# Memory cross-attention: a deeper software pipeline over the four heads, with PSUM pair groups renumbered to match

A Trainium2 kernel in raw Bass, reviewed for correctness before it was run.

## The reference

~~~python
import numpy as np
import jax
import jax.numpy as jnp
from jax import lax
D_MODEL = 1024
BATCH = 1
SEQ = 512
DEPTH = 4
CHUNK = 64
N_MIXERS = 3
N_A = (DEPTH + 2) // 3
N_B = (DEPTH + 1) // 3
N_C = DEPTH // 3
EPS = 1e-6
ROPE_THETA = 500000.0
GM_BLOCK = 128
GM_HID = 2 * D_MODEL
GM_GROUPS = 8
SSD_D_INNER = 2 * D_MODEL
SSD_HEAD_DIM = 64
SSD_HEADS = SSD_D_INNER // SSD_HEAD_DIM
SSD_GROUPS = 8
SSD_STATE = 128
SSD_CONV = 4
SSD_CHUNK = 128
SSD_CONV_CH = SSD_D_INNER + 2 * SSD_GROUPS * SSD_STATE
SSD_IN = SSD_D_INNER + SSD_CONV_CH + SSD_HEADS
DSA_HEADS = 16
DSA_KV_HEADS = 4
DSA_HEAD_DIM = 64
DSA_IDX_HEADS = 8
DSA_IDX_DIM = 64
DSA_TOPK_MAX = 256
DSA_QBLOCK = 128
DSA_Q_W = DSA_HEADS * DSA_HEAD_DIM
DSA_KV_W = DSA_KV_HEADS * DSA_HEAD_DIM
DSA_QI_W = DSA_IDX_HEADS * DSA_IDX_DIM
DSA_IN = DSA_Q_W + 2 * DSA_KV_W + DSA_QI_W + DSA_IDX_DIM + DSA_IDX_HEADS
MEM_LEN = 256
XA_HEADS = 4
XA_HEAD_DIM = 128
XA_W = XA_HEADS * XA_HEAD_DIM
FFN_HID = 4 * D_MODEL
kernel_name = 'hybrid_chunk_causal_encoder'
def rms_norm(x, gain):
    x32 = x.astype(jnp.float32)
    y = x32 * lax.rsqrt(jnp.mean(x32 * x32, axis=-1, keepdims=True) + EPS)
    return y.astype(x.dtype) * gain
def rope_partial(x, positions):
    rot = x.shape[-1] // 4
    half = rot // 2
    inv_freq = ROPE_THETA ** (-jnp.arange(half, dtype=jnp.float32) / half)
    ang = positions.astype(jnp.float32)[..., None] * inv_freq
    cos = jnp.cos(ang)[:, :, None, :]
    sin = jnp.sin(ang)[:, :, None, :]
    xr = x[..., :rot].astype(jnp.float32)
    x1, x2 = xr[..., :half], xr[..., half:]
    r = jnp.concatenate([x1 * cos - x2 * sin, x2 * cos + x1 * sin], axis=-1).astype(x.dtype)
    return jnp.concatenate([r, x[..., rot:]], axis=-1)
def gmlp_mixer(h, w_in, v_norm, w_s, b_s, w_out):
    B_, S_, _ = h.shape
    uv = jax.nn.gelu(h @ w_in)
    u, v = uv[..., :GM_HID], uv[..., GM_HID:]
    v = rms_norm(v, v_norm)
    nb = S_ // GM_BLOCK
    v = v.reshape(B_, nb, GM_BLOCK, GM_GROUPS, GM_HID // GM_GROUPS)
    t = jnp.arange(GM_BLOCK)
    mask = (t[None, :] // CHUNK) <= (t[:, None] // CHUNK)
    ws = jnp.where(mask[None], w_s, 0)
    v = jnp.einsum('gts,bnsgc->bntgc', ws, v) + jnp.transpose(b_s)[None, None, :, :, None]
    v = v.reshape(B_, S_, GM_HID)
    return (u * v) @ w_out
def causal_dwconv(x, w, b):
    K = w.shape[0]
    y = lax.conv_general_dilated(x, w[:, None, :], window_strides=(1,), padding=[(K - 1, 0)],
                                 dimension_numbers=('NWC', 'WIO', 'NWC'),
                                 feature_group_count=x.shape[-1])
    return y + b
def ssd_mixer(h, w_in, conv_w, conv_b, dt_bias, a_log, d_skip, out_norm, w_out):
    B_, S_, _ = h.shape
    G, N, H, P, Q = SSD_GROUPS, SSD_STATE, SSD_HEADS, SSD_HEAD_DIM, SSD_CHUNK
    R = H // G
    nc = S_ // Q
    f32 = jnp.float32
    zxbcdt = h @ w_in
    z = zxbcdt[..., :SSD_D_INNER]
    xbc = zxbcdt[..., SSD_D_INNER:SSD_D_INNER + SSD_CONV_CH]
    dt = zxbcdt[..., SSD_D_INNER + SSD_CONV_CH:]
    xbc = jax.nn.silu(causal_dwconv(xbc, conv_w, conv_b))
    xs = xbc[..., :SSD_D_INNER]
    Bm = xbc[..., SSD_D_INNER:SSD_D_INNER + G * N]
    Cm = xbc[..., SSD_D_INNER + G * N:]
    dt = jax.nn.softplus((dt + dt_bias).astype(f32))
    A = -jnp.exp(a_log.astype(f32))
    xc = xs.reshape(B_, nc, Q, G, R, P).astype(f32)
    Bc = Bm.reshape(B_, nc, Q, G, N).astype(f32)
    Cc = Cm.reshape(B_, nc, Q, G, N).astype(f32)
    dtc = dt.reshape(B_, nc, Q, G, R)
    a_cum = jnp.cumsum(dtc * A.reshape(G, R), axis=2)
    xdt = xc * dtc[..., None]
    a_t = jnp.moveaxis(a_cum, 2, -1)
    tq = jnp.arange(Q)
    causal = tq[:, None] >= tq[None, :]
    seg = a_t[..., :, None] - a_t[..., None, :]
    L = jnp.exp(jnp.where(causal, seg, -jnp.inf))
    cb = jnp.einsum('bclgn,bcsgn->bcgls', Cc, Bc)
    y_diag = jnp.einsum('bcgrls,bcsgrp->bclgrp', L * cb[:, :, :, None], xdt)
    decay_states = jnp.exp(a_cum[:, :, -1:] - a_cum)
    states = jnp.einsum('bclgn,bclgrp->bcgrpn', Bc, xdt * decay_states[..., None])
    chunk_decay = jnp.exp(a_cum[:, :, -1])
    def step(carry, inp):
        st, dec = inp
        return carry * dec[..., None, None] + st, carry
    init = jnp.zeros((B_, G, R, P, N), f32)
    _, prev = lax.scan(step, init, (jnp.moveaxis(states, 1, 0), jnp.moveaxis(chunk_decay, 1, 0)))
    prev = jnp.moveaxis(prev, 0, 1)
    y_off = jnp.einsum('bclgn,bcgrpn->bclgrp', Cc, prev) * jnp.exp(a_cum)[..., None]
    y = y_diag + y_off + xc * d_skip.astype(f32).reshape(G, R)[..., None]
    y = y.reshape(B_, S_, SSD_D_INNER)
    g = (y * jax.nn.silu(z.astype(f32))).reshape(B_, S_, G, SSD_D_INNER // G)
    g = g * lax.rsqrt(jnp.mean(g * g, axis=-1, keepdims=True) + EPS)
    y = g.reshape(B_, S_, SSD_D_INNER).astype(h.dtype) * out_norm
    return y @ w_out
def dsa_mixer(h, positions, w_in, q_norm, k_norm, kidx_norm, w_out):
    B_, S_, _ = h.shape
    H, KVH, Dh, HI, DI = DSA_HEADS, DSA_KV_HEADS, DSA_HEAD_DIM, DSA_IDX_HEADS, DSA_IDX_DIM
    R = H // KVH
    f32 = jnp.float32
    o1 = DSA_Q_W
    o2 = o1 + DSA_KV_W
    o3 = o2 + DSA_KV_W
    o4 = o3 + DSA_QI_W
    o5 = o4 + DI
    proj = h @ w_in
    q = rope_partial(rms_norm(proj[..., :o1].reshape(B_, S_, H, Dh), q_norm), positions)
    k = rope_partial(rms_norm(proj[..., o1:o2].reshape(B_, S_, KVH, Dh), k_norm), positions)
    v = proj[..., o2:o3].reshape(B_, S_, KVH, Dh)
    qi = rope_partial(proj[..., o3:o4].reshape(B_, S_, HI, DI), positions)
    ki = rope_partial(rms_norm(proj[..., o4:o5], kidx_norm)[:, :, None, :], positions)[:, :, 0, :]
    wi = proj[..., o5:].astype(f32) * (HI ** -0.5 * DI ** -0.5)
    kv = jnp.concatenate([k, v], axis=-1)
    topk = min(DSA_TOPK_MAX, S_ // 4)
    nb = S_ // DSA_QBLOCK
    key_chunk = jnp.arange(S_) // CHUNK
    def to_blocks(a):
        return jnp.moveaxis(a.reshape(B_, nb, DSA_QBLOCK, *a.shape[2:]), 1, 0)
    def block_fn(args):
        qb, qib, wib, start = args
        q_chunk = (start + jnp.arange(DSA_QBLOCK)) // CHUNK
        admissible = key_chunk[None, :] <= q_chunk[:, None]
        logits = jnp.einsum('bqhd,bsd->bqhs', qib, ki)
        score = jnp.einsum('bqh,bqhs->bqs', wib, jax.nn.relu(logits).astype(f32))
        score = jnp.where(admissible[None], score, -jnp.inf)
        top_score, idx = lax.top_k(score, topk)
        valid = jnp.isfinite(top_score)
        kv_sel = jax.vmap(lambda kv_b, i_b: kv_b[i_b])(kv, idx)
        k_sel, v_sel = kv_sel[..., :Dh], kv_sel[..., Dh:]
        qg = qb.reshape(B_, DSA_QBLOCK, KVH, R, Dh)
        s = jnp.einsum('bqgrd,bqkgd->bqgrk', qg, k_sel).astype(f32) * (Dh ** -0.5)
        s = jnp.where(valid[:, :, None, None, :], s, -jnp.inf)
        p = jax.nn.softmax(s, axis=-1).astype(v_sel.dtype)
        o = jnp.einsum('bqgrk,bqkgd->bqgrd', p, v_sel)
        return o.reshape(B_, DSA_QBLOCK, H * Dh)
    starts = jnp.arange(nb, dtype=jnp.int32) * DSA_QBLOCK
    out = lax.map(block_fn, (to_blocks(q), to_blocks(qi), to_blocks(wi), starts))
    out = jnp.moveaxis(out, 0, 1).reshape(B_, S_, H * Dh)
    return out @ w_out
def memory_xattn(h, mem_n, w_q, w_kv, q_norm, k_norm, w_out):
    B_, S_, _ = h.shape
    M = mem_n.shape[1]
    q = rms_norm((h @ w_q).reshape(B_, S_, XA_HEADS, XA_HEAD_DIM), q_norm)
    kvm = mem_n @ w_kv
    k = rms_norm(kvm[..., :XA_W].reshape(B_, M, XA_HEADS, XA_HEAD_DIM), k_norm)
    v = kvm[..., XA_W:].reshape(B_, M, XA_HEADS, XA_HEAD_DIM)
    s = jnp.einsum('bshd,bmhd->bhsm', q, k).astype(jnp.float32) * (XA_HEAD_DIM ** -0.5)
    p = jax.nn.softmax(s, axis=-1).astype(v.dtype)
    o = jnp.einsum('bhsm,bmhd->bshd', p, v).reshape(B_, S_, XA_W)
    return o @ w_out
def sqrelu_ffn(h, w_up, w_down):
    return jnp.square(jax.nn.relu(h @ w_up)) @ w_down
def setup_inputs(seed: int = 0) -> dict:
    key = jax.random.key(seed)
    ks = jax.random.split(key, 32)
    f32 = jnp.float32
    def nrm(k, shape, scale):
        return jax.random.normal(k, shape, f32) * scale
    def gain(k, shape):
        return 1.0 + 0.02 * jax.random.normal(k, shape, f32)
    x = nrm(ks[0], (BATCH, SEQ, D_MODEL), 1.0)
    mem = nrm(ks[1], (BATCH, MEM_LEN, D_MODEL), 1.0)
    start = jax.random.randint(ks[2], (BATCH,), 0, 512, dtype=jnp.int32) * CHUNK
    positions = start[:, None] + jnp.arange(SEQ, dtype=jnp.int32)[None, :]
    dt0 = jnp.exp(jax.random.uniform(ks[12], (N_B, SSD_HEADS), f32, float(np.log(1e-3)), float(np.log(1e-1))))
    dt_bias = dt0 + jnp.log(-jnp.expm1(-dt0))
    a_log = jnp.log(jax.random.uniform(ks[13], (N_B, SSD_HEADS), f32, 1.0, 16.0))
    return {
        'x': x,
        'mem': mem,
        'positions': positions,
        'norm_mix': gain(ks[3], (DEPTH, D_MODEL)),
        'gm_w_in': nrm(ks[4], (N_A, D_MODEL, 2 * GM_HID), D_MODEL ** -0.5),
        'gm_v_norm': gain(ks[5], (N_A, GM_HID)),
        'gm_w_s': nrm(ks[6], (N_A, GM_GROUPS, GM_BLOCK, GM_BLOCK), GM_BLOCK ** -0.5),
        'gm_b_s': gain(ks[7], (N_A, GM_GROUPS, GM_BLOCK)),
        'gm_w_out': nrm(ks[8], (N_A, GM_HID, D_MODEL), GM_HID ** -0.5),
        'ssd_w_in': nrm(ks[9], (N_B, D_MODEL, SSD_IN), D_MODEL ** -0.5),
        'ssd_conv_w': nrm(ks[10], (N_B, SSD_CONV, SSD_CONV_CH), SSD_CONV ** -0.5),
        'ssd_conv_b': nrm(ks[11], (N_B, SSD_CONV_CH), 0.02),
        'ssd_dt_bias': dt_bias,
        'ssd_a_log': a_log,
        'ssd_d': gain(ks[14], (N_B, SSD_HEADS)),
        'ssd_out_norm': gain(ks[15], (N_B, SSD_D_INNER)),
        'ssd_w_out': nrm(ks[16], (N_B, SSD_D_INNER, D_MODEL), SSD_D_INNER ** -0.5),
        'dsa_w_in': nrm(ks[17], (N_C, D_MODEL, DSA_IN), D_MODEL ** -0.5),
        'dsa_q_norm': gain(ks[18], (N_C, DSA_HEAD_DIM)),
        'dsa_k_norm': gain(ks[19], (N_C, DSA_HEAD_DIM)),
        'dsa_kidx_norm': gain(ks[20], (N_C, DSA_IDX_DIM)),
        'dsa_w_out': nrm(ks[21], (N_C, DSA_Q_W, D_MODEL), DSA_Q_W ** -0.5),
        'norm_xa': gain(ks[22], (DEPTH, D_MODEL)),
        'norm_mem': gain(ks[23], (DEPTH, D_MODEL)),
        'xa_w_q': nrm(ks[24], (DEPTH, D_MODEL, XA_W), D_MODEL ** -0.5),
        'xa_w_kv': nrm(ks[25], (DEPTH, D_MODEL, 2 * XA_W), D_MODEL ** -0.5),
        'xa_q_norm': gain(ks[26], (DEPTH, XA_HEAD_DIM)),
        'xa_k_norm': gain(ks[27], (DEPTH, XA_HEAD_DIM)),
        'xa_w_out': nrm(ks[28], (DEPTH, XA_W, D_MODEL), XA_W ** -0.5),
        'norm_ffn': gain(ks[29], (DEPTH, D_MODEL)),
        'ffn_w_up': nrm(ks[30], (DEPTH, D_MODEL, FFN_HID), D_MODEL ** -0.5),
        'ffn_w_down': nrm(ks[31], (DEPTH, FFN_HID, D_MODEL), FFN_HID ** -0.5),
    }
def reference(x, mem, positions, norm_mix, gm_w_in, gm_v_norm, gm_w_s, gm_b_s, gm_w_out,
              ssd_w_in, ssd_conv_w, ssd_conv_b, ssd_dt_bias, ssd_a_log, ssd_d, ssd_out_norm, ssd_w_out,
              dsa_w_in, dsa_q_norm, dsa_k_norm, dsa_kidx_norm, dsa_w_out,
              norm_xa, norm_mem, xa_w_q, xa_w_kv, xa_q_norm, xa_k_norm, xa_w_out,
              norm_ffn, ffn_w_up, ffn_w_down):
    for i in range(DEPTH):
        kind = i % N_MIXERS
        j = i // N_MIXERS
        hn = rms_norm(x, norm_mix[i])
        if kind == 0:
            x = x + gmlp_mixer(hn, gm_w_in[j], gm_v_norm[j], gm_w_s[j], gm_b_s[j], gm_w_out[j])
        elif kind == 1:
            x = x + ssd_mixer(hn, ssd_w_in[j], ssd_conv_w[j], ssd_conv_b[j], ssd_dt_bias[j],
                              ssd_a_log[j], ssd_d[j], ssd_out_norm[j], ssd_w_out[j])
        else:
            x = x + dsa_mixer(hn, positions, dsa_w_in[j], dsa_q_norm[j], dsa_k_norm[j],
                              dsa_kidx_norm[j], dsa_w_out[j])
        x = x + memory_xattn(rms_norm(x, norm_xa[i]), rms_norm(mem, norm_mem[i]), xa_w_q[i],
                             xa_w_kv[i], xa_q_norm[i], xa_k_norm[i], xa_w_out[i])
        x = x + sqrelu_ffn(rms_norm(x, norm_ffn[i]), ffn_w_up[i], ffn_w_down[i])
    return x
_drawn_inputs = setup_inputs
def setup_inputs(seed=0):
    import zlib
    import numpy as np
    out = dict(_drawn_inputs(seed))
    spreads = {}
    factors = {'gm_v_norm': 4.073,
     'gm_b_s': 3.662,
     'ssd_conv_b': 3.529,
     'ssd_d': 7.764,
     'ssd_out_norm': 4.424,
     'dsa_q_norm': 8.0,
     'dsa_k_norm': 8.0,
     'dsa_kidx_norm': 8.0,
     'norm_xa': 8.0,
     'norm_mem': 8.0,
     'xa_q_norm': 8.0,
     'xa_k_norm': 8.0}
    for name, (base, spread) in spreads.items():
        noise = np.random.default_rng([zlib.crc32(name.encode()), seed]).standard_normal(out[name].shape)
        drawn = base * np.exp(spread * noise) if base else spread * noise
        out[name] = jnp.asarray(drawn.astype(out[name].dtype))
    for name, factor in factors.items():
        out[name] = (out[name] * factor).astype(out[name].dtype)
    return out
~~~

## The kernel before

This version passed the check below.

Parts that the change does not touch are left out, as marked.

~~~python
from contextlib import ExitStack
import concourse.bass as bass
import numpy as np
from concourse import mybir
F32 = mybir.dt.float32
F32R = mybir.dt.float32r
I32 = mybir.dt.int32
ALU = mybir.AluOpType
ACT = mybir.ActivationFunctionType
AX = mybir.AxisListType.X
ds = bass.ds
P = 128
D = 1024
KT = D // P
S = 512
TT = S // P
MEM = 256
MT = MEM // P
EPS = 1e-6
DEPTH = 4
GM_HID = 2048
GM_G = 8
XH = 4
XSCALE = 128 ** -0.5
FFN = 4096
HALF = FFN // 2
HT = HALF // P
SSD_IN = 6176
SSD_XBC = 2048
SSD_DT = 6144
NHEAD = 32
UNIT = 2048
CW = 256
TAB_MIX, TAB_XA, TAB_MEM, TAB_FFN = 0, 32, 64, 96
TAB_VN, TAB_ON, TAB_CB, TAB_XQ, TAB_XK = 0, 32, 48, 80, 84
TAB_DQ, TAB_DK, TAB_DI = 88, 89, 90
TAB1_ROWS = 91
LAYERS = ("gmlp", "ssd", "dsa", "gmlp")
UNITS = {"load": 0, "gmlp": 24, "ssd": 33, "dsa": 14, "xattn": 8, "ffn": 32, "store": 0}
GROUPS = {"load": 8, "gmlp": 29, "ssd": 45, "dsa": 79, "xattn": 18, "ffn": 24, "store": 4}
OWN = {"load": 8, "gmlp": 9, "ssd": 16, "dsa": 65, "xattn": 8, "ffn": 0, "store": 4}
PRB = 4
DH = 16
DI_H = 8
DSCALE = 64 ** -0.5
DSA_IN = 2120
DSA_K, DSA_V, DSA_QI, DSA_KI = 1024, 1280, 1536, 2048
HIDE = 1e30
OUT_OF_REACH = 3.3e38
TAKEN = 3.4e38
PI = 3.1415925
ROUND = 12582912.0
# ... lines 53 to 55 left out
SSD_G = 8
SSD_ACT = 17
SSD_DVE = 22
SSD_AUX = 8
SSD_AUX0 = 3
PAR_CW, PAR_CB, PAR_A, PAR_D, PAR_G = 0, 16, 20, 36, 38
OUT_GROUPS = 4
# ... lines 63 to 85 left out
def build(nc, t, out, phases):
    unit0, group0, own0 = [], [], []
    u = g = o = 0
    for kind, _ in phases:
        unit0.append(u), group0.append(g), own0.append(o)
        u, g, o = u + UNITS[kind], g + GROUPS[kind], o + OWN[kind]
    n_units = u
# ... lines 93 to 103 left out
    with ExitStack() as ctx:
# ... lines 105 to 114 left out
        def sem(name):
            return ctx.enter_context(nc.semaphore(name))
# ... lines 117 to 125 left out
        kv_at = top[0]
        k_t = sb("k_t", [P, XH, MEM])
        v_m = sb("v_m", [P, MT, 512])
        ws_t = sb("ws_t", [P, GM_G, P], at=where["k_t"])
# ... lines 130 to 137 left out
        rinv = sb("rinv", [P, 2, 4])
        q_scale = sb("q_scale", [P, XH, TT])
        nh16 = sb("nh16", [P, 16])
        big = top[0]
# ... lines 142 to 165 left out
        square_d = sb("square_d", [P, GM_HID], at=big + 32768 + 16384)
        q_raw = sb("q_raw", [P, XH, S], at=big)
        k_raw = sb("k_raw", [P, XH, MEM], at=big + 8192)
        prob = [sb(f"prob{i}", [P, TT, MEM], at=big + 12288 + 4096 * i) for i in range(2)]
        prob_t = [sb(f"prob_t{i}", [P, MT, S], at=big + 20480 + 4096 * i) for i in range(2)]
        o_hi = sb("o_hi", [P, XH, S], F32R, at=big + 28672)
        o_lo = sb("o_lo", [P, XH, S], F32R, at=big + 36864)
        y_f = sb("y_f", [P, 16, S], at=big)
        y_lo = sb("y_lo", [P, 16, S], F32R, at=big)
# ... lines 175 to 203 left out
        pair = [ctx.enter_context(nc.psum_tensor(f"pair{i}", [P, 2, S], F32)) for i in range(2)]
        aux = ctx.enter_context(nc.psum_tensor("aux", [P, 4, S], F32))
        mem_scratch = nc.dram_tensor("mem_scratch", [P, KT * MEM], F32, kind="Internal").ap()
# ... lines 207 to 234 left out
        prob_done = sem("prob_done")
        o_high, o_low = sem("o_high"), sem("o_low")
        half_out = sem("half_out")
        ws_in = sem("ws_in")
# ... lines 239 to 266 left out
        CH = {k: [] for k in ("sq", "var", "dvec")}
# ... lines 268 to 272 left out
        def split_high(act, n, adv=0, dmas=None):
            act.wait_ge(w_landed[n % 2], landed[n] + (8 * adv if dmas is None else dmas))
            if n >= 2 or not isinstance(adv, int):
                act.wait_ge(w_used, n - 1 + adv)
            nc.scalar.copy(w_hi[n % 2][:], stage[n % 2][:]).then_inc(w_high, 1)
        def split_low(vec, n, adv=0):
            vec.wait_ge(w_high, n + 1 + adv)
# ... lines 280 to 290 left out
        def free_pair(pe, g, adv=0):
            if g >= 2:
                pe.wait_ge(evac[g % 2], g // 2 + adv)
        def read_out(eng, g, adv=0):
            eng.wait_ge(evac[g % 2], g // 2 + 1 + adv)
        def three(psum, hi_w, lo_w, hi_x, lo_x, first, last):
# ... lines 297 to 330 left out
        def norm_act_squares(act, c, x_group):
            for k in range(KT // 2):
                read_out(act, x_group + k)
                if c.sq + k >= 2:
                    act.wait_ge(sq_used, c.sq + k - 1)
# ... lines 336 to 382 left out
        def norm_act_high(act, c, tiles=range(KT)):
            for kt in tiles:
                c.hn += 1
                act.wait_ge(hn_t, c.hn)
                nc.scalar.copy(hn_hi[:, kt, :], tmp[:, kt % 2, :]).then_inc(hn_high, 1)
        def hn_ready(pe, n):
            return lambda kt: pe.wait_ge(hn_low, KT * n + kt + 1)
# ... lines 390 to 412 left out
        def mem_norm_act(act, c):
            for k in range(KT):
                act.wait_ge(mn_t, c.mn + k + 1)
                nc.scalar.copy(mem_hi[:, k, :], tmp_m(k)).then_inc(mn_high, 1)
            c.mn += KT
        def mem_norm_pool(pool, l, u_free):
# ... lines 419 to 485 left out
        def load_act(act, ph, c):
            g = group0[ph]
            for k in range(KT // 2):
                read_out(act, g + 4 + k // 2)
                if k >= 2:
                    act.wait_ge(sq_used, k - 1)
# ... lines 492 to 494 left out
        def load_vec(vec, ph, c):
            g, o = group0[ph], own0[ph]
            for k in range(0, KT, 2):
                vec.wait_ge(own_done, o + k // 2 + 1)
# ... lines 499 to 510 left out
            nc.vector.tensor_copy(tab[2][:], pair[g % 2][:, 0, 0:P]).then_inc(evac[g % 2], 1)
            read_out(vec, g)
            nc.vector.tensor_tensor(tab[1][:, TAB_XK:TAB_XK + DEPTH], tab[1][:, TAB_XK:TAB_XK + DEPTH],
                                    tab[1][:, TAB_XQ:TAB_XQ + DEPTH], ALU.mult).then_inc(dve, 1)
# ... lines 515 to 568 left out
        def ffn_act(act, ph, l, c, x_group):
# ... lines 570 to 572 left out
            for half in range(2):
                a0 = a_base(ph) + 8 * half
                def up(i):
                    for j in range(2):
# ... lines 577 to 581 left out
                        act.wait_ge(a_sq, a0 + j + 1 + 2 * i)
                        nc.scalar.copy(hid_hi[:, ds(4 * i + 2 * j, 2), :], tmp[:]).then_inc(a_high, 1)
                repeat(act, 4, up, n == 0)
                n, g = n + 8, g + 8
# ... lines 586 to 591 left out
        def ffn_vec(vec, ph, l, c, x_group):
# ... lines 593 to 595 left out
            vec.wait_ge(rb_done, c.var)
            norm_tiles(vec, c, TAB_FFN + 8 * l, range(KT))
            n, g = unit0[ph], group0[ph]
            for half in range(2):
                a0 = a_base(ph) + 8 * half
                with vec.Fori(0, 4) as i:
                    for j in range(2):
                        split_low(vec, n + j + 1, 2 * i)
                        read_out(vec, g + j, i)
                        nc.vector.tensor_tensor(tmp[:], tmp[:], tmp[:], ALU.mult).then_inc(a_sq, 1)
                        vec.wait_ge(a_high, a0 + j + 1 + 2 * i)
                        nc.vector.tensor_tensor(hid_lo[:, ds(4 * i + 2 * j, 2), :], tmp[:],
                                                hid_hi[:, ds(4 * i + 2 * j, 2), :].bitcast(F32),
                                                ALU.subtract).then_inc(a_low, 1)
                n, g = n + 8, g + 8
                if half == 0 and l + 1 < DEPTH:
                    mem_norm_vec(vec, c, l + 1)
                with vec.Fori(0, 2) as i:
                    for j in range(4):
                        split_low(vec, n + j + 1, 4 * i)
                        if j % 2 == 1:
                            vec.wait_ge(w_used, n + j + 1 + 4 * i)
                            if half == 1:
                                read_out(vec, g - 12 + j // 2, i)
                            add_residual(vec, g + j // 2, 2 * i + j // 2)
                n, g = n + 8, g + 4
        def ffn_pool(pool, ph, l, c):
            pool_root(pool, c, TT)
            if l + 1 < DEPTH:
                mem_norm_pool(pool, l + 1, unit0[ph])
        def xattn_units(sp, ph, l):
            n = unit0[ph]
            for j in range(2):
                load_unit(sp, n + j, [(slot(n + j), cols(t["xa_w_kv"][l], j * CW))])
            for j in range(2):
                load_unit(sp, n + 2 + j, [(slot(n + j), cols(t["xa_w_kv"][l], 512 + j * CW))])
            for j in range(2):
                load_unit(sp, n + 4 + j, [(slot(n + j), cols(t["xa_w_q"][l], j * CW))])
            for j in range(2):
                load_unit(sp, n + 6 + j, [(slot(n + j, 4, 512), cols(t["xa_w_out"][l], j * 512, 512, kt=4))])
        def xattn_pe(pe, ph, l, c, x_group):
            n, g = unit0[ph], group0[ph]
            mem_ready = lambda kt: pe.wait_ge(mn_low, KT * l + kt + 1)
            mem_h, mem_l = (lambda kt: mem_hi[:, kt, :]), (lambda kt: mem_lo[:, kt, :])
            free_pair(pe, g)
            product(pe, n, g, mem_h, mem_l, ready=mem_ready, tokens=MEM)
            norm_pe_sums(pe, c)
            free_pair(pe, g + 1)
            product(pe, n + 1, g + 1, mem_h, mem_l, tokens=MEM)
            spread(pe, c, 2)
            for j in range(2):
                free_pair(pe, g + 2 + j)
                product_tok(pe, n + 2 + j, g + 2 + j, mem_hi, mem_lo, MT)
            for h in range(0, XH, 2):
                pe.wait_ge(sq_done, c.sq + 1)
                for i in range(2):
                    for tt in range(MT):
                        mm = nc.tensor.matmul(aux[:, 0, XH * tt + h + i:XH * tt + h + i + 1],
                                              sq[c.sq % 2][:, i, tt * P:(tt + 1) * P], ones, start=True, stop=True)
                mm.then_inc(sq_used, 1)
                c.sq += 1
# ... lines 657 to 664 left out
                c.sq += 1
            free_pair(pe, g + 4)
            product(pe, n + 4, g + 4, hn(hn_hi), hn(hn_lo), ready=hn_ready(pe, ph - 1))
            pe.wait_ge(rs_done, c.var + 1)
            for h in range(XH):
                for tt in range(MT):
                    col = XH * tt + h
                    mm = nc.tensor.matmul(aux[:, h // 2, (h % 2) * MEM + tt * P:(h % 2) * MEM + (tt + 1) * P],
                                          rs[:, col:col + 1].broadcast_to((P, P)), ident, start=True, stop=True)
            mm.then_inc(rb_done, 1)
            c.var += 1
            query_sums(0)
            free_pair(pe, g + 5)
            product(pe, n + 5, g + 5, hn(hn_hi), hn(hn_lo))
            pg = g + 6
            def scores(h):
                if h == 0:
                    pe.wait_ge(kn_done, XH * (l + 1))
                if h % 2 == 0:
                    read_out(pe, g + 4 + h // 2)
                if h == 1:
                    c.var += 2
                    pe.wait_ge(var_done, c.var)
                if h >= 2:
                    pe.wait_ge(exp_done, TT * (XH * l + h - 1))
                for tt in range(TT):
                    mm = nc.tensor.matmul(aux[:, 2 * (h % 2) + tt // 2, (tt % 2) * MEM:(tt % 2 + 1) * MEM],
                                          q_raw[:, h, tt * P:(tt + 1) * P], k_t[:, h, :], start=True, stop=True)
                mm.then_inc(score_done, 1)
            def turn(h):
                gg = pg + 2 * h
                pe.wait_ge(prob_done, XH * l + h + 1)
                free_pair(pe, gg)
                for m in range(MT):
                    for tt in range(TT):
                        mm = nc.tensor.transpose(pair[gg % 2][:, m, tt * P:(tt + 1) * P],
                                                 prob[h % 2][:, tt, m * P:(m + 1) * P], ident)
                mm.then_inc(own_done, 1)
            def values(h):
                gg = pg + 2 * h + 1
                read_out(pe, gg - 1)
                free_pair(pe, gg)
                for m in range(MT):
                    mm = nc.tensor.matmul(pair[gg % 2][:, 0, :], v_m[:, m, h * P:(h + 1) * P], prob_t[h % 2][:, m, :],
                                          start=m == 0, stop=m == MT - 1)
                mm.then_inc(own_done, 1)
            scores(0)
            query_sums(1)
            scores(1)
            for h in range(XH):
                turn(h)
                if h + 2 < XH:
                    scores(h + 2)
                values(h)
            for j in range(2):
                pe.wait_ge(w_low, n + 6 + j + 1)
                hi, lo = unit_w(n + j, 4, 512)
                for half in range(2):
                    gg = g + 14 + 2 * j + half
                    free_pair(pe, gg)
                    for kt in range(XH):
                        pe.wait_ge(o_low, XH * l + kt + 1)
                        for m in range(2):
                            cc = slice((2 * half + m) * P, (2 * half + m + 1) * P)
                            mm = three(pair[gg % 2][:, m, :], hi[:, kt, cc], lo[:, kt, cc], o_hi[:, kt, :], o_lo[:, kt, :],
                                       kt == 0, kt == XH - 1)
                    mm.then_inc(w_used if half else half_out, 1)
        def xattn_act(act, ph, l, c, x_group):
            n, g = unit0[ph], group0[ph]
            split_high(act, n + 1)
            norm_act_squares(act, c, x_group)
            split_high(act, n + 2)
            norm_act_high(act, c, range(4))
            split_high(act, n + 3)
            norm_act_high(act, c, range(4, KT))
            for j in range(2):
                read_out(act, g + j)
                act.wait_ge(sq_used, c.sq - 1)
                nc.scalar.activation(sq[c.sq % 2][:, :, 0:MEM], k_raw[:, 2 * j:2 * j + 2, :], ACT.Square).then_inc(sq_done, 1)
                c.sq += 1
            for j in range(2):
                act.wait_ge(w_used, n + 3 + j)
                nc.scalar.copy(v_m[:, :, j * CW:(j + 1) * CW], pair[(g + 2 + j) % 2][:, :, 0:CW]).then_inc(evac[(g + 2 + j) % 2], 1)
                split_high(act, n + 4 + j)
            split_high(act, n + 6)
            for j in range(2):
                read_out(act, g + 4 + j)
                act.wait_ge(sq_used, c.sq - 1)
                nc.scalar.activation(sq[c.sq % 2][:], q_raw[:, 2 * j:2 * j + 2, :], ACT.Square).then_inc(sq_done, 1)
                c.sq += 1
            split_high(act, n + 7)
            def exps(h):
                act.wait_ge(nb_done, XH * l + h + 1)
                if h >= 2:
                    act.wait_ge(own_done, own0[ph] + 2 * (h - 2) + 1)
                for tt in range(TT):
                    nc.scalar.activation(prob[h % 2][:, tt, :], aux[:, 2 * (h % 2) + tt // 2, (tt % 2) * MEM:(tt % 2 + 1) * MEM],
                                         ACT.Exp, bias=soft[:, h % 2, 1, tt:tt + 1], scale=q_scale[:, h, tt:tt + 1],
                                         accum_out=soft[:, h % 2, 2, tt:tt + 1]).then_inc(exp_done, 1)
            def high(h):
                act.wait_ge(own_done, own0[ph] + 2 * h + 2)
                nc.scalar.copy(o_hi[:, h, :], pair[(g + 7 + 2 * h) % 2][:, 0, :]).then_inc(o_high, 1)
            exps(0)
            exps(1)
            for h in range(XH):
                if h + 2 < XH:
                    exps(h + 2)
                high(h)
            split_high(act, n + 8)
        def xattn_vec(vec, ph, l, c, x_group):
            n, g = unit0[ph], group0[ph]
            split_low(vec, n + 1)
            vec.wait_ge(w_used, n + 1)
            nc.vector.tensor_copy(k_raw[:, 0:2, :], pair[g % 2][:, :, 0:MEM]).then_inc(evac[g % 2], 1)
            split_low(vec, n + 2)
            vec.wait_ge(sq_used, c.sq + KT // 2)
            c.sq += KT // 2
            make_var(vec, c, aux[:, 3, 0:TT], TT, 1.0 / D)
            vec.wait_ge(w_used, n + 2)
            nc.vector.tensor_copy(k_raw[:, 2:4, :], pair[(g + 1) % 2][:, :, 0:MEM]).then_inc(evac[(g + 1) % 2], 1)
            vec.wait_ge(rb_done, c.var)
            norm_tiles(vec, c, TAB_XA + 8 * l, range(4))
            split_low(vec, n + 3)
            norm_tiles(vec, c, TAB_XA + 8 * l, range(4, KT))
            vec.wait_ge(sq_used, c.sq + 2)
            c.sq += 2
            make_var(vec, c, aux[:, 0, 0:XH * MT], XH * MT, 1.0 / P)
            split_low(vec, n + 4)
            split_low(vec, n + 5)
            def raw_queries(j):
                vec.wait_ge(w_used, n + 5 + j)
                nc.vector.tensor_copy(q_raw[:, 2 * j:2 * j + 2, :], pair[(g + j) % 2][:]).then_inc(evac[(g + j) % 2], 1)
# ... lines 797 to 805 left out
            vec.wait_ge(rb_done, c.var)
            for h in range(XH):
                nc.vector.scalar_tensor_tensor(k_t[:, h, :], k_raw[:, h, :], tab[1][:, TAB_XK + l:TAB_XK + l + 1],
                                               aux[:, h // 2, (h % 2) * MEM:(h % 2 + 1) * MEM], ALU.mult,
                                               ALU.mult).then_inc(kn_done, 1)
            split_low(vec, n + 6)
            query_var(0)
            query_scales(0)
            raw_queries(1)
            def maxima(h):
                vec.wait_ge(score_done, XH * l + h + 1)
                a = 2 * (h % 2)
                nc.vector.reduce_max(soft[:, h % 2, 0, :].rearrange("p (a b) -> p a b", a=2),
                                     aux[:, a:a + 2, :].rearrange("p a (b m) -> p a b m", b=2), AX).then_inc(dve, 1)
                c.dv += 1
                vec.wait_ge(dve, c.dv)
                if h % 2 == 0:
                    vec.wait_ge(rb_done, c.var)
                nc.vector.scalar_tensor_tensor(soft[:, h % 2, 1, :], soft[:, h % 2, 0, :], -1.0, q_scale[:, h, :],
                                               ALU.mult, ALU.mult).then_inc(nb_done, 1)
            def norm(h):
                vec.wait_ge(exp_done, TT * (XH * l + h + 1))
                nc.vector.reciprocal(rinv[:, h % 2, :], soft[:, h % 2, 2, :]).then_inc(dve, 1)
                c.dv += 1
                vec.wait_ge(dve, c.dv)
                for tt in range(TT):
                    ins = nc.vector.tensor_scalar(prob[h % 2][:, tt, :], prob[h % 2][:, tt, :], rinv[:, h % 2, tt:tt + 1],
                                                  None, ALU.mult)
                ins.then_inc(prob_done, 1)
            def copy_turned(h):
                vec.wait_ge(own_done, own0[ph] + 2 * h + 1)
                gg = g + 6 + 2 * h
                nc.vector.tensor_copy(prob_t[h % 2][:], pair[gg % 2][:]).then_inc(evac[gg % 2], 1)
            def low(h):
                vec.wait_ge(o_high, XH * l + h + 1)
                gg = g + 7 + 2 * h
                nc.vector.tensor_tensor(o_lo[:, h, :], pair[gg % 2][:, 0, :], o_hi[:, h, :].bitcast(F32),
                                        ALU.subtract).then_inc(o_low, 1)
                nc.vector.tensor_copy(junk[:, 0:1], cst[:, 0:1]).then_inc(evac[gg % 2], 1)
            maxima(0)
            query_var(1)
            maxima(1)
            query_scales(1)
            split_low(vec, n + 7)
            for h in range(XH):
                norm(h)
                copy_turned(h)
                if h + 2 < XH:
                    maxima(h + 2)
                low(h)
            split_low(vec, n + 8)
            for k in range(4):
                gg = g + 14 + k
                if k % 2:
                    vec.wait_ge(w_used, n + 7 + k // 2)
                else:
                    vec.wait_ge(half_out, 2 * l + k // 2 + 1)
                add_residual(vec, gg, k)
        junk = sb("junk", [P, 4])
        def xattn_pool(pool, ph, l, c):
            pool_root(pool, c, TT)
            pool_root(pool, c, XH * MT)
            for j in range(2):
                pool_root(pool, c, 2 * TT, 2 * TT * j)
        UM = [("u", 0), ("u", 1)]
        for k in range(6):
            UM += [("m", k), ("u", k + 2)]
        UM += [("m", 6), ("m", 7)]
        def gmlp_units(sp, ph, l, j):
            w, n = t["gm_w_in"][j], unit0[ph]
            def v_units(i):
                for k in range(2):
                    load_unit(sp, n + k, [(slot(n + k), cols(w, GM_HID + (2 * i + k) * CW))], 2 * i)
            repeat(sp, 4, v_units, n == 0)
            n += 8
            with sp.Fori(0, 4) as i:
                for k in range(2):
                    load_unit(sp, n + k, [(slot(n + k), cols(w, (2 * i + k) * CW))], 2 * i)
            n += 8
            with sp.Fori(0, 2) as i:
                for k in range(4):
                    load_unit(sp, n + k, [(slot(n + k), cols(t["gm_w_out"][j], (2 * i + k // 2) * CW, k0=(k % 2) * D))], 4 * i)
        def gmlp_pe(pe, ph, l, j, c, x_group):
            n, g, o = unit0[ph], group0[ph], own0[ph]
            norm_pe_sums(pe, c)
            spread(pe, c, 2)
# ... lines 892 to 929 left out
        def gmlp_act(act, ph, l, j, c, x_group):
            n, g, o = unit0[ph], group0[ph], own0[ph]
            norm_act_squares(act, c, x_group)
            norm_act_high(act, c)
# ... lines 934 to 941 left out
            n, g = n + 8, g + 8
            read_out(act, g - 2)
            read_out(act, g - 1)
            for b in range(2):
                if b:
# ... lines 947 to 950 left out
            for q, (kind, k) in enumerate(UM):
# ... lines 952 to 962 left out
                else:
                    act.wait_ge(a_sq, a_base(ph) + k + 1)
                    nc.scalar.copy(uv_hi[:, :, 2 * k * P:(2 * k + 2) * P].rearrange("p b (c q) -> p c b q", c=2),
                                   tmp[:].rearrange("p c (b q) -> p c b q", b=TT)).then_inc(a_high, 1)
                g += 1
# ... lines 968 to 971 left out
        def gmlp_vec(vec, ph, l, j, c, x_group):
            n, g, o = unit0[ph], group0[ph], own0[ph]
            vec.wait_ge(sq_used, c.sq + KT // 2)
            c.sq += KT // 2
# ... lines 976 to 983 left out
            nc.vector.tensor_copy(ws_t[:], pair[g % 2][:].rearrange("p a (b t) -> p (a b) t", b=4)).then_inc(evac[g % 2], 1)
            read_out(vec, g)
            nc.vector.memset(ws_t[64:128, :, 0:64], 0.0).then_inc(ws_ready, 1)
            read_out(vec, g - 2)
            read_out(vec, g - 1)
            for b in range(2, TT):
                if b == 3:
# ... lines 991 to 1004 left out
            for q, (kind, k) in enumerate(UM):
# ... lines 1006 to 1011 left out
                else:
# ... lines 1013 to 1023 left out
                    ins.then_inc(evac[gg % 2], 1)
                    read_out(vec, gg)
                    read_out(vec, um_group["u", k])
                    nc.vector.tensor_tensor(tmp[:], tmp[:], u_t[:, 2 * k:2 * k + 2, :], ALU.mult).then_inc(a_sq, 1)
                    vec.wait_ge(a_high, a_base(ph) + k + 1)
# ... lines 1029 to 1063 left out
        def ssd_pe(pe, ph, c, x_group):
            n, g, o = unit0[ph], group0[ph], own0[ph]
            norm_pe_sums(pe, c)
            spread(pe, c, 2)
# ... lines 1068 to 1159 left out
        def ssd_act(act, ph, c, x_group):
            n, g, o = unit0[ph], group0[ph], own0[ph]
            norm_act_squares(act, c, x_group)
            norm_act_high(act, c)
# ... lines 1164 to 1170 left out
            with act.Fori(0, SSD_G // 2) as i:
                for p in range(2):
# ... lines 1173 to 1186 left out
                    split_high(act, u + 2, adv, 64 * i)
                    read_out(act, gg, ga)
                    did(nc.scalar.activation(xg[:], xg[:], ACT.Silu))
                    act.wait_ge(w_used, u + 2 + adv)
# ... lines 1191 to 1195 left out
                    split_high(act, u + 3, adv, 64 * i)
                    read_out(act, gg + 1, ga)
                    did(nc.scalar.activation(bc[:], bc[:], ACT.Silu))
                    act.wait_ge(w_used, u + 3 + adv)
                    nc.scalar.activation(zg[:], pair[(gg + 2) % 2][:], ACT.Silu).then_inc(evac[(gg + 2) % 2], 1)
                    k += 1
                    nc.scalar.copy(scrap[:], cst[:, 0:1]).then_inc(s_act, 1)
                    a = SSD_AUX * gv + SSD_AUX0
                    act.wait_ge(ssd_aux, a + 1)
                    did(nc.scalar.copy(b_tok[:], aux[:, 0, :]))
                    for r in range(4):
                        act.wait_ge(ssd_aux, a + 3 + r)
# ... lines 1208 to 1216 left out
            for k in range(8):
                nc.scalar.copy(y_hi[:, 2 * k:2 * k + 2, :], y_f[:, 2 * k:2 * k + 2, :]).then_inc(s_yhigh, 1)
            with act.Fori(0, 2) as i:
                for k in range(4):
                    split_high(act, n + k + 1, 4 * i)
        def ssd_vec(vec, ph, c, x_group):
            n, g, o = unit0[ph], group0[ph], own0[ph]
            vec.wait_ge(sq_used, c.sq + KT // 2)
            c.sq += KT // 2
# ... lines 1226 to 1267 left out
            with vec.Fori(0, SSD_G // 2) as i:
                for p in range(2):
# ... lines 1270 to 1309 left out
                    nc.vector.tensor_tensor(xdt[:].rearrange(f, r=4), px, spread64(dta_tok[:, 0, :, ds(4 * gv, 4)]),
                                            ALU.mult).then_inc(evac[(gg + 3) % 2], 1)
                    read_out(vec, gg + 3, ga)
                    nc.vector.tensor_tensor(xdd[:].rearrange(f, r=4), xdt[:].rearrange(f, r=4),
                                            spread64(dec_tok[:, :, ds(4 * gv, 4)]), ALU.mult).then_inc(s_xdd, 1)
# ... lines 1315 to 1350 left out
                    for ct in range(2):
# ... lines 1352 to 1355 left out
                        else:
                            ins.then_inc(evac[(gg + 4) % 2], 1)
                    read_out(vec, gg + 4, ga)
                    read_out(vec, gg + 2, ga)
                    nc.vector.tensor_tensor(xg[:], xg[:], zg[:], ALU.mult).then_inc(s_yz, 1)
                    vec.wait_ge(ssd_aux, a + 8)
# ... lines 1362 to 1395 left out
        STEPS = ([("qi", k, 2, None, True) for k in range(2)] + [("ki", 0, 1, TAB_DI, True)]
                 + [("q", k, 2, TAB_DQ, True) for k in range(4)] + [("k", k, 2, TAB_DK, True) for k in range(2)]
                 + [("v", 0, 0, None, False)])
        N_STEPS = len(STEPS)
        NORMED = [s_ for s_, st in enumerate(STEPS) if st[3] is not None]
        ROTATED = [s_ for s_, st in enumerate(STEPS) if st[4]]
        HEADS = [(b, h) for b in range(TT) for h in range(DH)]
# ... lines 1403 to 1421 left out
        def dsa_pe(pe, ph, c, x_group):
            n, g, o = unit0[ph], group0[ph], own0[ph]
            norm_pe_sums(pe, c)
            spread(pe, c, 2)
            v0 = c.var
            for s_ in range(N_STEPS + 2):
# ... lines 1428 to 1445 left out
                if STEPS[s_ - 2][4] if 2 <= s_ else False:
# ... lines 1447 to 1449 left out
                    else:
                        read_out(pe, g + s_ - 2)
                    if k:
                        pe.wait_ge(d_rope, k)
# ... lines 1454 to 1479 left out
            for b in range(1, TT):
                for h in range(DI_H):
# ... lines 1482 to 1486 left out
                    k += 1
            def scores(i):
                b, h = HEADS[i]
                rows, ht = head_q(h)
                if i >= 2:
                    pe.wait_ge(d_nb, i - 1)
                nc.tensor.matmul(aux[:, 2 + i % 2, 0:(b + 1) * P], q_d[rows, ht, b * P:(b + 1) * P], k_d[rows, h // 4, 0:(b + 1) * P],
                                 start=True, stop=True).then_inc(d_score, 1)
            def turn(i):
                b, h = HEADS[i]
                q = gg + 1 + i
# ... lines 1498 to 1501 left out
                mm.then_inc(own_done, 1)
            def values(i):
                b, h = HEADS[i]
                rows, ht = head_q(h)
                read_out(pe, gg + 1 + i)
                if i == 0:
                    pe.wait_ge(d_relu, DI_H * (TT - 1))
# ... lines 1509 to 1514 left out
            for i in range(len(HEADS) + 3):
                if i < len(HEADS):
                    scores(i)
                if 2 <= i < len(HEADS) + 2:
                    turn(i - 2)
                if i >= 3:
                    values(i - 3)
            g2 = gg + 1 + len(HEADS)
            pe.wait_ge(d_olow, len(HEADS) // 2)
# ... lines 1524 to 1526 left out
        def dsa_act(act, ph, c, x_group):
            n, g, o = unit0[ph], group0[ph], own0[ph]
            norm_act_squares(act, c, x_group)
            norm_act_high(act, c)
# ... lines 1531 to 1533 left out
            for s_ in range(N_STEPS):
                split_high(act, n + s_ + 1)
                if s_ in NORMED:
                    k = NORMED.index(s_)
                    read_out(act, g + s_)
                    if k >= 2:
                        act.wait_ge(d_sum, k - 1)
                    m = STEPS[s_][2]
                    nc.scalar.activation(sq[k % 2][:, 0:m, :], made(s_)[:, 0:m, :], ACT.Square).then_inc(d_sq, 1)
                if STEPS[s_][0] == "v":
                    act.wait_ge(w_used, n + s_ + 1)
                    nc.scalar.copy(v_d[:], pair[(g + s_) % 2][:].rearrange("p a (b m) -> p (a b) m", b=2)).then_inc(evac[(g + s_) % 2], 1)
            k = 0
            act.wait_ge(d_rope, len(ROTATED))
# ... lines 1548 to 1555 left out
            def exps(i):
                b, h = HEADS[i]
                act.wait_ge(d_nb, i + 1)
                nc.scalar.activation(pr_d[i % PRB][:, 0:(b + 1) * P], pr_d[i % PRB][:, 0:(b + 1) * P], ACT.Exp,
                                     bias=soft_d[:, i % PRB, 1:2], scale=DSCALE, accum_out=soft_d[:, i % PRB, 2:3]).then_inc(d_exp, 1)
            def copy_turned(i):
                b, h = HEADS[i]
                q = gg + 1 + i
                act.wait_ge(own_done, o + 2 + i)
                if i >= 2:
                    act.wait_ge(d_out, i - 1)
                nc.scalar.copy(pt_d[i % 2][:, 0:(b + 1) * P], pair[q % 2][:, 0, 0:(b + 1) * P]).then_inc(evac[q % 2], 1)
            def high(i):
                b, h = HEADS[i]
                act.wait_ge(d_out, i + 1)
                nc.scalar.copy(hn_hi[:, h // 2, b * P:(b + 1) * P], aux[:, (i // 2) % 2, 0:P]).then_inc(d_ohigh, 1)
            for i in range(len(HEADS) + 4):
                if i < len(HEADS):
                    exps(i)
                if 2 <= i < len(HEADS) + 2:
                    copy_turned(i - 2)
                if i >= 4 and i % 2 == 1:
                    high(i - 4)
            for k in range(4):
                split_high(act, n + N_STEPS + k + 1)
        def dsa_vec(vec, ph, c, x_group):
            n, g, o = unit0[ph], group0[ph], own0[ph]
            vec.wait_ge(sq_used, c.sq + KT // 2)
            c.sq += KT // 2
# ... lines 1585 to 1636 left out
            nc.vector.tensor_scalar(wi_tok[:], pair[gg % 2][:, 0, :].rearrange("p (b m) -> p b m", b=TT)[:, :, P - DI_H:P],
                                    DI_H ** -0.5 * 64 ** -0.5, None, ALU.mult).then_inc(evac[gg % 2], 1)
            read_out(vec, gg)
            own(nc.vector.memset(msk[:, 0, 0:P], 0.0))
            own(nc.vector.memset(msk[0:64, 0, 64:P], -HIDE))
# ... lines 1642 to 1654 left out
            def top_round(b):
                a = msk[:, b, 0:(b + 1) * P]
                own(nc.vector.max(top8[:], a))
                own(nc.vector.match_replace(a, top8[:], a, -TAKEN))
            def scores(i):
                b, h = HEADS[i]
                w = (b + 1) * P
# ... lines 1662 to 1667 left out
            def inverse(i):
                vec.wait_ge(d_exp, i + 1)
                nc.vector.reciprocal(soft_d[:, i % PRB, 3:4], soft_d[:, i % PRB, 2:3]).then_inc(d_inv, 1)
            def low(i):
                b, h = HEADS[i]
                vec.wait_ge(d_ohigh, i // 2 + 1)
                nc.vector.tensor_tensor(hn_lo[:, h // 2, b * P:(b + 1) * P], aux[:, (i // 2) % 2, 0:P],
                                        hn_hi[:, h // 2, b * P:(b + 1) * P].bitcast(F32), ALU.subtract).then_inc(d_olow, 1)
            for i in range(len(HEADS) + 5):
                if i < len(HEADS):
                    scores(i)
                    b, h = HEADS[i]
                    if b + 1 < TT:
# ... lines 1681 to 1687 left out
                if i >= 5 and i % 2 == 0:
                    low(i - 5)
            g2 = gg + 1 + len(HEADS)
            for k in range(4):
# ... lines 1692 to 1713 left out
        def store_pe(pe, ph):
            g = group0[ph]
            for tt in range(TT):
                free_pair(pe, g)
                if tt == 0:
                    for k in range(4):
                        read_out(pe, g - 4 + k)
                for kt in range(KT):
                    mm = nc.tensor.transpose(pair[g % 2][:, kt // 4, (kt % 4) * P:(kt % 4 + 1) * P],
# ... lines 1723 to 1725 left out
        def store_vec(vec, ph):
            g, o = group0[ph], own0[ph]
            for tt in range(TT):
                vec.wait_ge(own_done, o + tt + 1)
# ... lines 1730 to 1738 left out
        A_ADD = {"gmlp": 8, "ffn": 16}
# ... lines 1740 to 1830 left out
N_LOADS = 25
DSA_DMAS = {2: 3, 7: 4, 8: 4}
# ... lines 1833 to 1837 left out
_INS = ["x", "mem", "positions", "norm_mix", "gm_w_in", "gm_v_norm", "gm_w_s", "gm_b_s", "gm_w_out", "ssd_w_in",
# ... lines 1839 to 1846 left out
def kernel(**inputs):
# ... lines 1848 to 1851 left out
    for name, a in [(name, np.ascontiguousarray(inputs[name])) for name in _INS] + [("constants", constants())]:
        arrays[f"in_{name}"] = a
        t[name] = nc.dram_tensor(f"in_{name}", a.shape, mybir.dt.from_np(a.dtype), kind="ExternalInput").ap()
    out = nc.dram_tensor("out_0", (1, S, D), F32, kind="ExternalOutput").ap()
# ... lines 1856 to 1858 left out
~~~

## The change

The change staggers the per-head stages of the cross-attention so that PE does not wait on one head's softmax and transposed-probability copy before it starts the next head's work. PE now issues turn(0), scores(2), turn(1), values(0), scores(3), then alternates turn(h) with values(h-1) and ends with values(3). The tuples `TURNED` and `VALUED` give each stage its new place in the sequence of PSUM pair groups and `own_done` counts, and ACT and DVE use the same tuples. The DVE stream is written out by hand in the matching order, with `split_low(vec, n + 7)` moved behind the first normalisation.

~~~diff
--- before.py
+++ after.py
@@ -622,8 +622,9 @@
         def ffn_pool(pool, ph, l, c):
             pool_root(pool, c, TT)
             if l + 1 < DEPTH:
                 mem_norm_pool(pool, l + 1, unit0[ph])
+        TURNED, VALUED = (0, 1, 3, 5), (2, 4, 6, 7)
         def xattn_units(sp, ph, l):
             n = unit0[ph]
             for j in range(2):
                 load_unit(sp, n + j, [(slot(n + j), cols(t["xa_w_kv"][l], j * CW))])
@@ -691,32 +692,36 @@
                     mm = nc.tensor.matmul(aux[:, 2 * (h % 2) + tt // 2, (tt % 2) * MEM:(tt % 2 + 1) * MEM],
                                           q_raw[:, h, tt * P:(tt + 1) * P], k_t[:, h, :], start=True, stop=True)
                 mm.then_inc(score_done, 1)
             def turn(h):
-                gg = pg + 2 * h
+                gg = pg + TURNED[h]
                 pe.wait_ge(prob_done, XH * l + h + 1)
                 free_pair(pe, gg)
                 for m in range(MT):
                     for tt in range(TT):
                         mm = nc.tensor.transpose(pair[gg % 2][:, m, tt * P:(tt + 1) * P],
                                                  prob[h % 2][:, tt, m * P:(m + 1) * P], ident)
                 mm.then_inc(own_done, 1)
             def values(h):
-                gg = pg + 2 * h + 1
-                read_out(pe, gg - 1)
+                gg = pg + VALUED[h]
+                read_out(pe, pg + TURNED[h])
                 free_pair(pe, gg)
                 for m in range(MT):
                     mm = nc.tensor.matmul(pair[gg % 2][:, 0, :], v_m[:, m, h * P:(h + 1) * P], prob_t[h % 2][:, m, :],
                                           start=m == 0, stop=m == MT - 1)
                 mm.then_inc(own_done, 1)
             scores(0)
             query_sums(1)
             scores(1)
-            for h in range(XH):
+            turn(0)
+            scores(2)
+            turn(1)
+            values(0)
+            scores(3)
+            for h in range(2, XH):
                 turn(h)
-                if h + 2 < XH:
-                    scores(h + 2)
-                values(h)
+                values(h - 1)
+            values(XH - 1)
             for j in range(2):
                 pe.wait_ge(w_low, n + 6 + j + 1)
                 hi, lo = unit_w(n + j, 4, 512)
                 for half in range(2):
@@ -755,16 +760,16 @@
             split_high(act, n + 7)
             def exps(h):
                 act.wait_ge(nb_done, XH * l + h + 1)
                 if h >= 2:
-                    act.wait_ge(own_done, own0[ph] + 2 * (h - 2) + 1)
+                    act.wait_ge(own_done, own0[ph] + TURNED[h - 2] + 1)
                 for tt in range(TT):
                     nc.scalar.activation(prob[h % 2][:, tt, :], aux[:, 2 * (h % 2) + tt // 2, (tt % 2) * MEM:(tt % 2 + 1) * MEM],
                                          ACT.Exp, bias=soft[:, h % 2, 1, tt:tt + 1], scale=q_scale[:, h, tt:tt + 1],
                                          accum_out=soft[:, h % 2, 2, tt:tt + 1]).then_inc(exp_done, 1)
             def high(h):
-                act.wait_ge(own_done, own0[ph] + 2 * h + 2)
-                nc.scalar.copy(o_hi[:, h, :], pair[(g + 7 + 2 * h) % 2][:, 0, :]).then_inc(o_high, 1)
+                act.wait_ge(own_done, own0[ph] + VALUED[h] + 1)
+                nc.scalar.copy(o_hi[:, h, :], pair[(g + 6 + VALUED[h]) % 2][:, 0, :]).then_inc(o_high, 1)
             exps(0)
             exps(1)
             for h in range(XH):
                 if h + 2 < XH:
@@ -832,28 +837,36 @@
                     ins = nc.vector.tensor_scalar(prob[h % 2][:, tt, :], prob[h % 2][:, tt, :], rinv[:, h % 2, tt:tt + 1],
                                                   None, ALU.mult)
                 ins.then_inc(prob_done, 1)
             def copy_turned(h):
-                vec.wait_ge(own_done, own0[ph] + 2 * h + 1)
-                gg = g + 6 + 2 * h
+                vec.wait_ge(own_done, own0[ph] + TURNED[h] + 1)
+                gg = g + 6 + TURNED[h]
                 nc.vector.tensor_copy(prob_t[h % 2][:], pair[gg % 2][:]).then_inc(evac[gg % 2], 1)
             def low(h):
                 vec.wait_ge(o_high, XH * l + h + 1)
-                gg = g + 7 + 2 * h
+                gg = g + 6 + VALUED[h]
                 nc.vector.tensor_tensor(o_lo[:, h, :], pair[gg % 2][:, 0, :], o_hi[:, h, :].bitcast(F32),
                                         ALU.subtract).then_inc(o_low, 1)
                 nc.vector.tensor_copy(junk[:, 0:1], cst[:, 0:1]).then_inc(evac[gg % 2], 1)
             maxima(0)
             query_var(1)
             maxima(1)
             query_scales(1)
+            norm(0)
             split_low(vec, n + 7)
-            for h in range(XH):
-                norm(h)
-                copy_turned(h)
-                if h + 2 < XH:
-                    maxima(h + 2)
-                low(h)
+            copy_turned(0)
+            norm(1)
+            maxima(2)
+            copy_turned(1)
+            low(0)
+            norm(2)
+            maxima(3)
+            copy_turned(2)
+            low(1)
+            norm(3)
+            copy_turned(3)
+            low(2)
+            low(3)
             split_low(vec, n + 8)
             for k in range(4):
                 gg = g + 14 + k
                 if k % 2:
~~~

## The check

The check is the build for the chip, then a run in the instruction-level simulator with its race detector on. The run must end, and the outputs must be finite and agree with the reference within bounds. The ways it can end:

A. it passes
B. a data race: two accesses to the same memory (SBUF, PSUM or DRAM) that nothing orders, a PSUM bank conflict among them
C. a semaphore race: a wait that different increments can meet, or an increment or clear that is not ordered with a wait and can change what the wait sees
D. deadlock or hang: instructions wait on each other for ever, whether the build finds the cycle, the simulator stops, or the run times out
E. NaN or inf turns up in an output or on the way
F. wrong values: finite, but they differ from the reference by more than the check allows
G. a read of memory that was never written or still holds another tile's data, or an access out of bounds
H. the build refuses the kernel: no space, an operand or instruction that the hardware rules do not allow, or a check of the builder such as low-precision accumulation
I. the chip stops the program with an error

## The review, before the run

Notation: T, V and S are turn, values and scores on PE. E and H are exps and high on ACT. M, N, C and L are maxima, norm, copy_turned and low on DVE.

**Numbering.** PE issues T0, T1, V0, T2, V1, T3, V2, V3. These fall on slots 0 to 7, exactly `TURNED = (0,1,3,5)` and `VALUED = (2,4,6,7)`. `own_done` therefore reaches slot+1 at each stage. The total is still 8 and the output groups still start at g+14.

**evac order.** DVE evacuates in the order C0, C1, L0, C2, L1, C3, L2, L3, which is again slots 0 to 7. Each parity's count rises in group order. `free_pair` and `read_out` get the increments they mean.

**Deadlock.** The streams are:
- PE: S0 S1 T0 S2 T1 V0 S3 T2 V1 T3 V2 V3.
- ACT: E0 E1 E2 H0 E3 H1 H2 H3.
- DVE: M0 M1 N0 C0 N1 M2 C1 L0 N2 M3 C2 L1 N3 C3 L2 L3.

M2 needs S2, which is ahead of T1. L0 needs H0, behind E2, which needs M2, already issued. M3 needs S3, which follows V0. V1 needs C1 and L0. V2 needs L1. V3 needs C3. No cycle appears. Moving `split_low(vec, n + 7)` only delays a value that PE needs after V3.

**Reused buffers.**
- `prob_t[0]`: C2 waits `own_done` 4, past V0 (3). `prob_t[1]`: C3 waits 6, past V1 (5). Safe.
- `prob[h % 2]`: E2 and E3 wait for T0 and T1. Safe.
- `soft`: M2 and M3 follow N0 and N1, whose `exp_done` waits and completed reciprocals cover the readers. Safe.
- `rinv`: N2 waits on E2, which waits on T0, which waits on N0's `prob_done`. N3 is ordered after N1 the same way. Safe.
- aux: S2 and S3 wait `exp_done` for heads 0 and 1, so their banks are free. Safe.
- pair: ACT reads in `high`, then DVE reads behind `o_high`. PE rewrites behind `evac`. No bank conflict.

Shapes, operands and arithmetic are unchanged.

**The place to distrust: `junk`.** Every `low(h)` ends with `nc.vector.tensor_copy(junk[:, 0:1], cst[:, 0:1]).then_inc(evac[gg % 2], 1)`, and all four write the same column. Nothing in DVE's own stream waits for the `evac` increment of that copy, so where no `dve` wait (in `norm` or `maxima`) stands between two of them, the order has to come round through PE.

Formerly L(h) held group pg+2h+1. V(h+1) waited in `free_pair` for exactly that group's evac. Then `own_done`, `high` and `o_high` brought the order back to DVE before L(h+1).

With the new slots:
- L0 (slot 2) to L1: V1 is slot 4 and waits for slot 2. Ordered.
- L1 (slot 4) to L2: V2 is slot 6 and waits for slot 4. Ordered.
- L2 (slot 6) to L3: V3 is slot 7 and waits for slot 5, which is C3. C3 precedes L2.

DVE's only wait between L2 and L3 is `vec.wait_ge(o_high, XH * l + h + 1)`. It is met by H3 after V3, neither of which waits for L2. The two writes to `junk[:, 0:1]` are therefore unordered by any semaphore. PE first waits for L2's evac at group g+14, after V3.

Program order on DVE is not clearly enough. The Trainium skill's VectorE page says the per-op drain is not a data-visibility fence. This kernel itself puts `read_out(vec, g)` between `tensor_copy(ws_t[:], ...)` and the `memset` over part of `ws_t`, a wait that serves only a write after a write on one engine.

The bytes are never used, so values would be right. The intervening `tensor_tensor` makes real harm unlikely. A detector that needs a semaphore path would still report the pair. The doubt left is whether it exempts same-engine write-after-write.

Chances: A 0.34, B 0.58, C 0.02, D 0.02, E 0.005, F 0.02, G 0.005, H 0.005, I 0.005.

Forecast: B

## The result

The version failed with a data race.

~~~text
RaceCondition: Single-core race (core 0)
WRITE(junk_147) without proper synchronization with prior op WRITE(junk_147) which is DVE instruction #199, but this WRITE is only synchronized with DVE instructions through #197.
Prior Instruction I-14321 : DVE TensorCopy out=[dt.float32@junk_147_set:[[4, 128], [1, 1]]] in=[dt.float32@cst_68_set:[[648, 128], [1, 1]]]  update:S[evac1]++1
Current Instruction I-14324 : DVE TensorCopy out=[dt.float32@junk_147_set:[[4, 128], [1, 1]]] in=[dt.float32@cst_68_set:[[648, 128], [1, 1]]]  update:S[evac0]++1
~~~

## The repair

A later version passed the same check. Against the failing version:

~~~diff
--- before.py
+++ after.py
@@ -840,19 +840,19 @@
             def copy_turned(h):
                 vec.wait_ge(own_done, own0[ph] + TURNED[h] + 1)
                 gg = g + 6 + TURNED[h]
                 nc.vector.tensor_copy(prob_t[h % 2][:], pair[gg % 2][:]).then_inc(evac[gg % 2], 1)
             def low(h):
                 vec.wait_ge(o_high, XH * l + h + 1)
                 gg = g + 6 + VALUED[h]
                 nc.vector.tensor_tensor(o_lo[:, h, :], pair[gg % 2][:, 0, :], o_hi[:, h, :].bitcast(F32),
                                         ALU.subtract).then_inc(o_low, 1)
-                nc.vector.tensor_copy(junk[:, 0:1], cst[:, 0:1]).then_inc(evac[gg % 2], 1)
+                nc.vector.tensor_copy(junk[:, h:h + 1], cst[:, 0:1]).then_inc(evac[gg % 2], 1)
             maxima(0)
             query_var(1)
             maxima(1)
             query_scales(1)
             norm(0)
             split_low(vec, n + 7)
             copy_turned(0)
             norm(1)
             maxima(2)
~~~

## Why

**The fault.** Every `low(h)` ends with `nc.vector.tensor_copy(junk[:, 0:1], cst[:, 0:1]).then_inc(evac[gg % 2], 1)`. The copy exists to carry the `evac` increment, because the `tensor_tensor` before it already increments `o_low`. All four heads write the same column of `junk`. Within a block DVE has no wait on `evac` between one of these writes and the next, so where no `dve` wait (in `norm` or `maxima`) stands between them, the ordering must come back through PE and ACT.

**Before the change.** `low(h)` released group pg+2h+1, and `values(h+1)` used group pg+2h+3. `free_pair` in `values(h+1)` therefore waited for exactly that release. From there `own_done`, `high(h+1)` and `o_high` led back to the wait at the top of `low(h+1)`. Each `junk` write was ordered after the previous one as a by-product of pair reuse, and also by the `dve` wait in `norm(h+1)`, which stood between `low(h)` and `low(h+1)`.

**After the change.** `VALUED = (2, 4, 6, 7)` puts the last two value groups on neighbouring slots, hence on different pairs. Take the xattn block whose group0 is 8+29 = 37, if load and gmlp precede it.
- Then pg = 43. `low(2)` releases group 49 through `evac[1]`, and `low(3)` releases group 50 through `evac[0]`.
- `values(3)` on group 50 runs `free_pair`, which waits for `evac[0]` to reach 25, meaning groups 0 to 48. Group 48 is slot 5, which is `copy_turned(3)`.
- Its `read_out(pe, pg + TURNED[3])` asks for the same count.
- `high(3)` waits only for `own_done`, and `low(3)` only for `o_high`.

Nothing on this path waits for `low(2)`.

**The message.** DVE issues `copy_turned(3)`, then the `tensor_tensor` and `junk` copy of `low(2)`, then `low(3)`. If waits are not numbered among DVE instructions, these first three are #197, #198 and #199. That matches "only synchronized with DVE instructions through #197" and the prior write at #199.

The updates also match: the prior write has `S[evac1]++1` and the current one `S[evac0]++1`. Inside a block, `low(0)` to `low(2)` share one semaphore and only `low(3)` uses the other. The step from I-14321 to I-14324 fits one wait and one `tensor_tensor` between the two copies.

**The repair.** Its only changed line is `nc.vector.tensor_copy(junk[:, h:h + 1], cst[:, 0:1]).then_inc(evac[gg % 2], 1)`. Each head now writes its own column, and `junk = sb("junk", [P, 4])` has four for `XH = 4`. Within a block no two writes overlap, so no ordering between them is needed. This removes the conflict rather than hiding it. The next block's write to the same column comes after that head's release has been consumed by PE in later pair reuse.

The new slots, the `own_done` counts and the hand-written DVE order stay as they were and passed with the repair. They were not wrong in themselves. They removed the ordering that the shared column had relied on.

Waiting on DVE for `low(2)`'s release before `low(3)`'s copy should also serve, at the cost of one more wait. This was not run.

**Not settled.** The tool does not name the layer. The parity fits an xattn block with odd group0, which the first one has if the phases run in the reference's order. Whether DVE numbering skips waits is inferred from the fit.

## On a chip

Probably no harm: both writes put the same `cst[:, 0:1]` value into a column that no shown line reads, so either order leaves the same bytes and the `evac` increments still happen. This rests on the code. The Trainium skill's VectorE page reports stale same-engine reads after writes, but gives no measurement of a write after a write.

## The review in hindsight

The review named the fault and chose the right letter. The deciding step was to ask, for each pair of consecutive `low` calls, which group the next `values` waits for: "V3 is slot 7 and waits for slot 5, which is C3. C3 precedes L2." The tool's "through #197" is that same gap.

The open doubt was whether the detector exempts two writes from one engine. The review's evidence against an exemption was the `read_out(vec, g)` between the `ws_t` copy and the `memset`, and the result bears that out.

One remark could have been firmer. It says "The intervening `tensor_tensor` makes real harm unlikely", yet the code gives a better reason, besides the unused bytes that the review names: both copies write the same value from `cst[:, 0:1]`.

## What to carry to other kernels

When a change renumbers slots or reorders pipeline stages, list every buffer that was ordered only as a by-product of the old slot reuse, scratch tiles included, and trace the wait chain again for each consecutive pair of writes. Check the ends of the pipeline separately: here the first two pairs stayed ordered and only the last, on neighbouring slots, did not. This race detector did not accept DVE program order as ordering two writes to the same bytes, so dummy writes that only carry an increment need separate bytes, a wait or an explicit drain, or a chain through other engines that has been traced for each pair.
